# A change to a kernel

A Trainium2 kernel in raw Bass. Each change is traced through the code before it is run; then its result is given, and at the end why.

## The inputs

From the reference program:

~~~python
D_MODEL = 1024
BATCH = 1
SEQ = 1024
DEPTH = 2
GRID_W = 64
CTX_LEN = 256
RET_HEADS = 8
RET_DK = 64
RET_DV = 64
QK_WIDTH = RET_HEADS * RET_DK
RET_WIDTH = RET_HEADS * RET_DV
CONV_CH = 512
CONV_WIDTH = 31
MIX_WIDTH = RET_WIDTH + CONV_CH
D_FF = 4 * D_MODEL
CHUNK = 128
ROPE_BASE = 10000.0
LN_EPS = 1e-5
DEEPNORM_ALPHA = (2 * DEPTH) ** 0.25
DEEPNORM_BETA = (8 * DEPTH) ** -0.25
Q_OFF = 0
K_OFF = Q_OFF + QK_WIDTH
V_OFF = K_OFF + QK_WIDTH
G_OFF = V_OFF + RET_WIDTH
A_OFF = G_OFF + RET_WIDTH
B_OFF = A_OFF + CONV_CH
IN_WIDTH = B_OFF + CONV_CH
kernel_name = 'hybrid_retention_conformer_dit'
_drawn_inputs = setup_inputs
def setup_inputs(seed: int = 0) -> dict:
    key = jax.random.key(seed)
    ks = jax.random.split(key, 22)
    f32 = jnp.float32
    def nrm(k, shape, s):
        return jax.random.normal(k, shape, f32) * s
    base_rate = jnp.log(-jnp.log1p(-(2.0 ** (-5.0 - jnp.arange(RET_HEADS, dtype=f32)))))
    v_scale = jnp.ones((IN_WIDTH,), f32).at[V_OFF:G_OFF].set(DEEPNORM_BETA)
    return {
        'x': nrm(ks[0], (BATCH, SEQ, D_MODEL), 1.0),
        'c': nrm(ks[1], (BATCH, D_MODEL), 1.0),
        'ctx': nrm(ks[2], (BATCH, CTX_LEN, D_MODEL), 1.0),
        'c_ctx': nrm(ks[3], (D_MODEL,), 1.0),
        'w_ada': nrm(ks[4], (DEPTH, D_MODEL, 6 * D_MODEL), 0.5 * D_MODEL ** -0.5),
        'b_ada': nrm(ks[5], (DEPTH, 6 * D_MODEL), 0.01),
        'w_in': nrm(ks[6], (DEPTH, D_MODEL, IN_WIDTH), D_MODEL ** -0.5) * v_scale,
        'ret_log_rate_fwd': base_rate + nrm(ks[7], (DEPTH, RET_HEADS), 0.1),
        'ret_log_rate_bwd': base_rate + nrm(ks[8], (DEPTH, RET_HEADS), 0.1),
        'ret_gn_w': 1.0 + nrm(ks[9], (DEPTH, RET_WIDTH), 0.02),
        'ret_gn_b': nrm(ks[10], (DEPTH, RET_WIDTH), 0.02),
        'conv_w': nrm(ks[11], (DEPTH, CONV_WIDTH, CONV_CH), CONV_WIDTH ** -0.5),
        'conv_b': nrm(ks[12], (DEPTH, CONV_CH), 0.02),
        'conv_ln_w': 1.0 + nrm(ks[13], (DEPTH, CONV_CH), 0.02),
        'conv_ln_b': nrm(ks[14], (DEPTH, CONV_CH), 0.02),
        'w_out': nrm(ks[15], (DEPTH, MIX_WIDTH, D_MODEL), DEEPNORM_BETA * MIX_WIDTH ** -0.5),
        'ln1_w': 1.0 + nrm(ks[16], (DEPTH, D_MODEL), 0.02),
        'ln1_b': nrm(ks[17], (DEPTH, D_MODEL), 0.02),
        'w_ff1': nrm(ks[18], (DEPTH, D_MODEL, D_FF), D_MODEL ** -0.5),
        'w_ff2': nrm(ks[19], (DEPTH, D_FF, D_MODEL), DEEPNORM_BETA * D_FF ** -0.5),
        'ln2_w': 1.0 + nrm(ks[20], (DEPTH, D_MODEL), 0.02),
        'ln2_b': nrm(ks[21], (DEPTH, D_MODEL), 0.02),
    }
def setup_inputs(seed=0):
    import zlib
    import numpy as np
    out = dict(_drawn_inputs(seed))
    spreads = {}
    factors = {'b_ada': 6.312,
     'ret_log_rate_fwd': 22.648,
     'ret_log_rate_bwd': 22.712,
     'ret_gn_w': 41.925,
     'ret_gn_b': 41.938,
     'conv_b': 8.0,
     'conv_ln_w': 34.129,
     'conv_ln_b': 34.402}
    for name, (base, spread) in spreads.items():
        noise = np.random.default_rng([zlib.crc32(name.encode()), seed]).standard_normal(out[name].shape)
        drawn = base * np.exp(spread * noise) if base else spread * noise
        out[name] = jnp.asarray(drawn.astype(out[name].dtype))
    for name, factor in factors.items():
        out[name] = (out[name] * factor).astype(out[name].dtype)
    return out
~~~

## The kernel

This version passes the check below. Parts that the changes do not touch are left out, as marked.

~~~python
from contextlib import ExitStack
import numpy as np
import concourse.bass as bass
from concourse import mybir
from concourse.alu_op_type import AluOpType as ALU
F32 = mybir.dt.float32
F32R = mybir.dt.float32r
ACT = mybir.ActivationFunctionType
AX = mybir.AxisListType
P = 128
D = 1024
KT = D // P
DEPTH = 2
CTX_TILES, LAT_TILES = 2, 8
NT = CTX_TILES + LAT_TILES
NTOK = NT * P
HEADS, DK = 8, 64
PAIRS = HEADS // 2
CONV = 512
TAPS = 31
# ... lines 21 to 26 left out
K_SCALE = DK ** -0.5
UNIT = 1024
BLK = 256
NBLK = FF // BLK
# ... lines 31 to 36 stand in the diff
def chunks_of(layer):
    lat = [(CTX_TILES, 4), (CTX_TILES + 4, 4)]
    return ([(0, CTX_TILES)] if layer < DEPTH - 1 else []) + lat
# ... lines 40 to 46 stand in the diff
ADA_OWN = list(range(ADA_FIRST, 6))
ADA_PIECES_FIRST = ADA_FIRST * KT
ADA_PIECES_OWN = len(ADA_OWN) * KT
# ... lines 50 to 55 stand in the diff
    steps = []
# ... lines 57 to 72 stand in the diff
    finished, stored, pause, consumed, fetches = [], [], 3, False, [5]
    def load_units(count):
        for u, _ in loads[:count]:
            plan.append(("load", u))
# ... lines 77 to 82 left out
    while n < len(steps) or posts or len(valued) < PAIRS * len(tiles) or pieces or finished or stored:
# ... lines 84 to 106 left out
        else:
            late = n > len(steps) + 1
            following = [x for x in ready if x not in scored][:1]
            for x in following:
                plan.append(("scores", *x, late))
                scored.add(x)
            for p, t in now:
                plan.append(("values", p, t, late))
# ... lines 115 to 121 stand in the diff
                if t == run_order(layer, p)[-1]:
                    taps.append((p, 0))
            plan.append(("evac", evacs[0]))
# ... lines 125 to 144 stand in the diff
            ct, a = taps.pop(0)
            b = a
            while b < len(chain) and room > 0:
                room -= P * chunks_of(layer)[chain[b][1]][1] // 2
# ... lines 149 to 156 left out
        elif pieces:
# ... lines 158 to 161 left out
            if k == KT - 1:
                finished.append(s)
                pause = 2
        if n == 3:
            plan.append(("masks",))
# ... lines 167 to 172 stand in the diff
    dist = i[None, :] - i[:, None]
    cols = np.stack([-(i + 1), -(P - i), -(P - 1 - i), -i], axis=1)
    inv = np.power(f(10000.0), -(np.arange(DK // 4, dtype=f) / f(DK // 4))).astype(f)
# ... lines 176 to 180 left out
    rope = np.stack([np.concatenate([one, cos]), np.concatenate([0 * one, sin])], axis=1)
    rope = rope.reshape(NT, P, 2, DK // 2).transpose(1, 0, 2, 3)
    const = np.concatenate([np.eye(P, dtype=f), -np.maximum(dist, 0), -np.maximum(-dist, 0), cols], axis=1)
    return {"const_cols": np.ascontiguousarray(const, dtype=f),
            "const_rope": np.ascontiguousarray(rope, dtype=f)}
def layer_counts(l):
# ... lines 187 to 192 stand in the diff
        1: "kdec_done mask_arg mask_exp zero_set",
        2: "dec_op one_added",
# ... lines 195 to 198 left out
    }
    counts = {name: k for k, names in each.items() for name in names.split()}
# ... lines 201 to 211 stand in the diff
    for name in "h_done relu_done h_sq h_high h_split".split():
        counts[name] = hidden
    for name in "y_done y_gated y_read".split():
# ... lines 215 to 218 left out
def build(nc, x, c, ctx, c_ctx, w_ada, b_ada, w_in, rate_f, rate_b, gn_w, gn_b, conv_w, conv_b,
          cln_w, cln_b, w_out, ln1_w, ln1_b, w_ff1, w_ff2, ln2_w, ln2_b, const_cols, const_rope, out):
    es = ExitStack()
    with es:
# ... lines 223 to 229 left out
        g_d = nc.dram_tensor("gate_rows", (DEPTH, NTOK, 512), F32, kind="Internal").ap()
        cv_d = nc.dram_tensor("conv_columns", (DEPTH, 4, P, NTOK), F32, kind="Internal").ap()
        x_d = nc.dram_tensor("residual_rows", (LAT_TILES * P, D), F32, kind="Internal").ap()
# ... lines 233 to 236 left out
        x_hi, x_lo = x_hl[:, 0], x_hl[:, 1]
# ... lines 238 to 259 left out
        ident = keep(P)
# ... lines 261 to 280 left out
        X = work[:, XA:YA].rearrange("p (t d) -> p t d", d=D)
# ... lines 282 to 286 left out
        v_sb = m(NT, P)
        qk_t = m(NT, 2, P)
        rope = m(NT, 2, DK // 2)
        qk_raw = m(2, 2 * P)
        qk_rot = m(2, 2 * P)
        rot_tmp = m(2 * P)
        v_dec = m(2 * P)
        g_out = m(2, P)
# ... lines 295 to 307 left out
        rows = y(2, 512)
# ... lines 309 to 322 left out
        banks = [es.enter_context(nc.psum_tensor(f"bank{i}", [P, 512], F32)) for i in range(8)]
        ps_proj = banks[0:PROJ_BANKS]
        ps_tr, ps_u = banks[4][:, 0:2 * P], banks[4][:, 2 * P:]
# ... lines 326 to 341 left out
        S = {name: sem(name) for name in counts}
        S.update({name: [sem(f"{name}{i}") for i in range(2)] for name in pairs})
        def counted_before(l):
            base = {name: 0 for name in S}
            for before in range(l):
                for part in layer_counts(before):
                    for name, count in part.items():
                        base[name] += count
# ... lines 350 to 355 stand in the diff
            if u < IN_UNITS:
                kind, i = group = group_of_unit(u)
                if kind == "AB":
                    at = (5, 4)[u - UNIT_OF[group]] * 512 + i * P
                    return [(slice(0, UNIT), w_in[l, :, at:at + P].rearrange("(k p) n -> p k n", p=P))]
                parts = []
                for kk in range(2):
                    k = 2 * (u - UNIT_OF[group]) + kk
                    w = w_in[l, k * P:(k + 1) * P, :]
                    src = w[:, 0:4 * 512].rearrange("p (s c) -> p s c", s=4)[:, :, i * P:(i + 1) * P]
# ... lines 366 to 386 left out
        def slot(s, part):
            if s < 4:
                return (w_hi, w_lo)[part][:, s, :]
            return (h_hi, h_lo)[part][:, :, :].rearrange("p a b -> p (a b)")[:, (s - 4) * UNIT:(s - 3) * UNIT]
# ... lines 391 to 396 left out
        def unit_released(eng, l, u):
            s0 = BEFORE[l]
            if u < IN_UNITS:
                kind, i = group = group_of_unit(u)
                part = u - UNIT_OF[group]
# ... lines 402 to 408 stand in the diff
                if part < 3:
                    eng.wait_ge(w_used, 18 * l + 12 + 3 * g + part + 1)
                else:
                    eng.wait_ge(S["z_done"], s0["z_done"] + (g + 1) * len(tiles_of(l)))
# ... lines 413 to 443 left out
        def split_low(pool, l, u):
# ... lines 445 to 447 left out
            nc.gpsimd.tensor_tensor(slot(s, 1), raw[:, un % 2, :], slot(s, 0).bitcast(F32), ALU.subtract).then_inc(w_ready, 1)
        def three_passes(out_ps, hi, lo, whi, wlo, first, last):
# ... lines 450 to 456 stand in the diff
                if first_tile and k % 2 == 0:
# ... lines 458 to 465 stand in the diff
        def in_chunks(l, which):
            chunks = chunks_of(l)
# ... lines 468 to 510 left out
        def ln_source_ready(eng, l, which, t_last):
            if which:
                eng.wait_ge(S["ln1_done"], BEFORE[l]["ln1_done"] + tiles_of(l).index(t_last) + 1)
            elif l:
                eng.wait_ge(S["ln2_done"], BEFORE[l - 1]["ln2_done"] + tiles_of(l - 1).index(t_last) + 1)
            else:
                eng.wait_ge(x_in[[CTX_TILES - 1, CTX_TILES + 3, NT - 1].index(t_last)], 16)
        def conv_ranges(l):
            lat = 2 * REACH + CTX_TILES * P
            runs = [(CTX_TILES * P, 512, lat), (CTX_TILES * P + 512, 512, lat + 512)]
# ... lines 521 to 528 stand in the diff
        block = es.enter_context(nc.Block())
        @block.sync
        def _(sp):
            sp.dma_start(ident, const_cols[:, 0:P]).then_inc(const_in, 16)
# ... lines 533 to 570 left out
            for l in range(DEPTH):
# ... lines 572 to 583 left out
                sp.dma_start(dist, const_cols[:, P:3 * P].rearrange("p (a b) -> p a b", b=P)).then_inc(S["rope_in"], 16)
                sp.dma_start(rope, const_rope).then_inc(S["rope_in"], 16)
# ... lines 586 to 627 stand in the diff
                            sp.wait_ge(S["conv_op"], s0["conv_op"] + (ct + 1) * TAPS * R)
                            c0 = conv_ranges(l)[0][0]
                            sp.dma_start(cv_d[l, ct, :, c0:], acc[:, c0:]).then_inc(S["cv_st"], 16)
# ... lines 631 to 641 left out
                def residual(j):
# ... lines 643 to 646 left out
                    if l:
                        src = x_d[(t - CTX_TILES) * P:(t - CTX_TILES + 1) * P, :]
                    elif t < CTX_TILES:
                        src = ctx[0, t * P:(t + 1) * P, :]
                    else:
                        src = x[0, (t - CTX_TILES) * P:(t - CTX_TILES + 1) * P, :]
# ... lines 653 to 659 stand in the diff
                    if j == 4:
                        modulation(l, 1, S["mod2_in"])
                    sp.wait_ge(S["mix_a"], s0["mix_a"] + j - 1)
                    gates_of(j)
# ... lines 664 to 706 left out
        def _(pe):
# ... lines 708 to 717 left out
            def transpose_step(l, which, j):
# ... lines 719 to 725 left out
                for i in range(n):
                    mm = nc.tensor.transpose(tr_bank(which, j)[:, i * P:(i + 1) * P], X[:, t0 + i, k * P:(k + 1) * P], ident)
                mm.then_inc(S["tr_in"], 1)
            for l in range(DEPTH):
# ... lines 730 to 744 stand in the diff
                    s, cols = slot_of(l, u), slice(t0 * P, (t0 + nt) * P)
                    if t == run_order(l, p)[0]:
                        pe.wait_ge(w_ready, l * LAYER_UNITS + u + 1)
                    for k in range(KT):
                        if kind == "B" and p == 0:
                            pe.wait_ge(S["split_in"], s0["split_in"] + KT * t + k + 1)
                        wc, o = slice(k * P, (k + 1) * P), out_ps[:, 0:nt * P]
                        nc.tensor.matmul(o, slot(s, 0)[:, wc], x_hi[:, k, cols], start=k == 0, stop=False)
                        nc.tensor.matmul(o, slot(s, 0)[:, wc], x_lo[:, k, cols], start=False, stop=False)
                        mm = nc.tensor.matmul(o, slot(s, 1)[:, wc], x_hi[:, k, cols], start=False, stop=k == KT - 1)
# ... lines 755 to 764 left out
                for a in plan:
                    if a[0] == "proj":
                        i = a[1]
# ... lines 768 to 793 stand in the diff
                        pe.wait_ge(S["qd_done"], s0["qd_done"] + r + 1)
                        if late:
                            pe.wait_ge(S["evac_q"], s0["evac_q"] + n * PAIRS)
# ... lines 797 to 799 left out
                        nc.tensor.matmul(ps_scores(r, late), qk_t[:, t, 1, :], q_diag[:, r % 2, :], start=True, stop=True).then_inc(S["score_done"], 1)
                    elif a[0] == "values":
                        _, p, t, late = a
# ... lines 803 to 814 left out
                        nc.tensor.matmul(ps_o[:, P:3 * P], qk_t[:, t, 0, :], s_diag[:, r % 2, :], start=True, stop=True).then_inc(S["val_done"], 1)
                    elif a[0] == "ada":
                        _, s, k = a
# ... lines 818 to 824 left out
                for st in range(n + 3):
                    if st < n:
                        pe.wait_ge(S["cv_in"][st % 2], s0["cv_in"] + 16 * (st // 2 + 1))
                        if st >= 2:
# ... lines 829 to 835 stand in the diff
                            pe.wait_ge(S["conv_op"], s0["conv_op"] + 4 * TAPS * len(chunks))
                        for ct in range(4):
                            mm = nc.tensor.transpose(ps_c[st % 2][:, ct * P:(ct + 1) * P], cv_in[:, st % 2, ct, :], ident)
                        mm.then_inc(S["cvt_done"], 1)
                    j = st - 2
                    if 0 <= j < n:
# ... lines 842 to 845 left out
                        for k in range(KT):
                            mm = nc.tensor.transpose(ps_m[k // 4][:, (k % 4) * P:(k % 4 + 1) * P], X[:, T[j], k * P:(k + 1) * P], ident)
# ... lines 848 to 932 left out
        def _(act):
# ... lines 934 to 955 left out
            for l in range(DEPTH):
# ... lines 957 to 962 left out
                for j in range(N_IN0):
# ... lines 964 to 967 left out
                    if l and j in (4, 12):
# ... lines 969 to 975 stand in the diff
                        split_high(act, l, a[1], None)
                    elif a[0] == "ada_load":
                        _, s, k = a
# ... lines 979 to 999 left out
                    elif a[0] == "evac":
                        i = a[1]
                        kind, p, t = steps[i]
                        ps = ps_proj[i % PROJ_BANKS]
                        if kind == "A":
# ... lines 1005 to 1037 stand in the diff
                            r64 = slice(h * DK, (h + 1) * DK)
                            last = nc.scalar.activation(kv_u[r64, t, :, :], ps_u[r64, h * P:(h + 1) * P].rearrange("p (a b) -> p a b", b=DK), ACT.Copy)
                        last.then_inc(S["u_evac"], 1)
                    elif a[0] == "scores":
                        _, p, t, late = a
# ... lines 1043 to 1049 stand in the diff
                        last.then_inc(S["qd_done"], 1)
                    elif a[0] == "values":
                        _, p, t, late = a
                        r = row_of(l, p, t)
                        act.wait_ge(S["scan_op"], s0["scan_op"] + 2 * NT * (p + 1))
                        if r >= 2:
                            act.wait_ge(S["val_done"], s0["val_done"] + r - 1)
# ... lines 1057 to 1155 left out
        def _(pool):
# ... lines 1157 to 1160 left out
            for l in range(DEPTH):
# ... lines 1162 to 1165 left out
                pool.wait_ge(S["split_in"], s0["split_in"] + N_IN0)
                if l:
# ... lines 1168 to 1191 stand in the diff
                            pool.wait_ge(S["rot_done"], s0["rot_done"] + 2 * q)
                        for e in range(2):
                            nc.gpsimd.tensor_tensor(dst[:, :, :, e], src[:, :, :, e], cos, ALU.mult).then_inc(S["rot_part"], 1)
                            nc.gpsimd.tensor_tensor(tmp[:, :, :, e], src[:, :, :, 1 - e], sin, ALU.mult).then_inc(S["rot_part"], 1)
# ... lines 1196 to 1210 stand in the diff
                        o = X[:, T[j], 0:512]
                        if j == 0:
                            pool.wait_ge(S["rows_in"], s0["rows_in"] + 32)
                        pool.wait_ge(S["gn_norm"], s0["gn_norm"] + j + 1)
                        nc.gpsimd.tensor_tensor(o, o, rows[:, 0, :], ALU.mult).then_inc(S["gn_aff"], 1)
                        pool.wait_ge(S["gn_aff"], s0["gn_aff"] + 2 * j + 1)
                        nc.gpsimd.tensor_tensor(o, o, rows[:, 1, :], ALU.add).then_inc(S["gn_aff"], 1)
# ... lines 1218 to 1274 left out
        def _(dve):
# ... lines 1276 to 1280 left out
            def ada_bias(s):
                dve.wait_ge(ada_used, KT * (s + 1))
                dve.wait_ge(bias_in, 64 * max(s + 1, ADA_FIRST))
                for q in range(4):
                    row = ada_bias_rows(s, q)
                    last = nc.vector.tensor_tensor(row, ada_bank(s)[32 * q:32 * q + 2, 0:2 * P], row, ALU.add)
# ... lines 1287 to 1313 left out
            for l in range(DEPTH):
                s0, T = BEFORE[l], tiles_of(l)
                n = len(T)
                for s in range(0 if l else ADA_FIRST):
                    dve.wait_ge(mod_turned, s + 1)
                    turned = banks[s][:, 0:2 * P].rearrange("p (b q r) -> p b q r", b=2, r=32)[:, :, :, 0:2].rearrange("p b q c -> p c q b")
# ... lines 1320 to 1327 left out
                nc.vector.memset(u_t[:, :, 0:REACH], 0.0)
                mid = REACH + CTX_TILES * P
# ... lines 1330 to 1336 stand in the diff
                B_ORDER = [1, 0] + list(range(NT - 1, CTX_TILES - 1, -1))
                for a in plan:
                    if a[0] == "evac" and steps[a[1]][0] == "A":
                        i = a[1]
# ... lines 1341 to 1347 stand in the diff
                        nc.vector.tensor_tensor(u_t[:, ct % 2, at:at + nt * P], ps_proj[i % PROJ_BANKS][:, 0:nt * P], sig[:, 0:nt * P], ALU.mult).then_inc(S["glu_done"], 1)
                    elif a[0] == "ada_row":
                        ada_bias(a[1])
                    elif a[0] == "masks":
# ... lines 1352 to 1355 left out
                        for h in range(HEADS):
                            link(nc.vector.tensor_scalar(masks[:, h, :], dist[:, 1, :], decay[:, 1, h:h + 1], None, ALU.mult))
                            last = nc.vector.scalar_tensor_tensor(masks[:, h, :], dist[:, 0, :], decay[:, 0, h:h + 1], masks[:, h, :], ALU.mult, ALU.add)
# ... lines 1359 to 1383 left out
                    elif a[0] == "values":
# ... lines 1385 to 1395 left out
                        for h in range(2):
                            last = nc.vector.scalar_tensor_tensor(both[:, h, :], by_dir[:, h, 0, :], q_dec[:, 2 * p + h, 0:1], both[:, h, :], ALU.mult, ALU.add)
# ... lines 1398 to 1420 left out
                                nc.vector.tensor_scalar(acc_ps, taps_in, wcol, cb[:, ct:ct + 1], ALU.mult, ALU.add).then_inc(S["conv_op"], 1)
# ... lines 1422 to 1424 left out
                                nc.vector.scalar_tensor_tensor(into, taps_in, wcol, acc_ps, ALU.mult, ALU.add).then_inc(S["conv_op"], 1)
# ... lines 1426 to 1447 left out
                def low_part(j):
                    dve.wait_ge(S["mix_hi"], s0["mix_hi"] + j + 1)
                    cols = slice(T[j] * P, (T[j] + 1) * P)
                    for half in range(2):
                        last = nc.vector.tensor_tensor(x_lo[:, 4 * half:4 * half + 4, cols], banks[half][:, :].rearrange("p (a b) -> p a b", b=P),
# ... lines 1453 to 1583 left out
~~~

## The check

Each version is built for the chip and then run in the instruction-level simulator with its race detector on. The run must end, and the outputs must be finite and agree with the reference within bounds. A version can fail by a data race, a semaphore race, a deadlock, NaN or inf, wrong values, a read of memory that it has not written, or a refusal by the build. The simulator fills memory that was never written with NaN and refuses most reads of bytes that still belong to an earlier tile.

## Change 1, to the kernel above

~~~diff
--- before.py
+++ after.py
@@ -31,6 +31,7 @@
 RING = 6
 IN_UNITS, OUT_UNITS = 24, 8
 LAYER_UNITS = IN_UNITS + OUT_UNITS + 4 * NBLK
+FIRST_ROWS = 2
 UT = REACH + CTX_TILES * P + 2 * REACH + LAT_TILES * P + REACH
 def tiles_of(layer):
     return list(range(0 if layer < DEPTH - 1 else CTX_TILES, NT))
@@ -40,7 +41,8 @@
 def run_order(layer, i):
     runs = list(range(len(chunks_of(layer))))
     return runs[1:] + runs[:1] if layer == 0 and i else runs
-GROUPS = [("AB", 0), ("AB", 1), ("Q", 0), ("AB", 2), ("Q", 1), ("AB", 3), ("Q", 2), ("Q", 3)]
+GROUPS = [("AB", 0), ("AB", 1), ("Q", 0), ("AB", 2), ("Q", 1), ("Q", 2), ("AB", 3), ("Q", 3)]
+IN_HALVES = (3,)
 UNIT_OF = {group: sum(2 if kind == "AB" else 4 for kind, _ in GROUPS[:i]) for i, group in enumerate(GROUPS)}
 PROJ_BANKS = 3
 ADA_FIRST = 2
@@ -50,6 +52,8 @@
 def conv_chain(layer):
     lat = len(chunks_of(layer)) - 2
     return [(tap, r) for r in (*range(lat, lat + 2), *range(lat)) for tap in range(TAPS)]
+def last_kind(group):
+    return "G" if group[1] in IN_HALVES else "Q"
 def mix_in_plan(layer):
     tiles = tiles_of(layer)
     runs = len(chunks_of(layer))
@@ -57,16 +61,18 @@
     for kind, i in GROUPS:
         if kind == "AB":
             steps += [(half, i, r) for r in run_order(layer, i) for half in "BA"]
+        elif i in IN_HALVES:
+            steps += [("K", i, t) for t in range(NT)] + [("G", i, t) for t in tiles]
         else:
             steps += [(kind, i, t) for t in range(NT)]
     def last_step(u):
         group = max((g for g in GROUPS if UNIT_OF[g] <= u), key=UNIT_OF.get)
-        kind = group[0] if group[0] == "Q" else "BA"[u - UNIT_OF[group]]
+        kind = last_kind(group) if group[0] == "Q" else "BA"[u - UNIT_OF[group]]
         return max(n for n, st in enumerate(steps) if st[:2] == (kind, group[1]))
     loads = [(u, 0 if u < RING else last_step(u - RING)) for u in range(4, IN_UNITS + 4)]
     chain = conv_chain(layer)
     group_end = {last_step(UNIT_OF[g] + (1 if g[0] == "AB" else 3)) for g in GROUPS}
-    plan, evacs, posts, ready = [], list(range(len(steps))), [i for i, st in enumerate(steps) if st[0] == "Q"], []
+    plan, evacs, posts, ready = [], list(range(len(steps))), [i for i, st in enumerate(steps) if st[0] in "QKG"], []
     scored, valued, scanned, evac_at, taps = set(), set(), set(), {}, []
     n = 0
     pieces = [(s, k) for s in (() if layer else ADA_OWN) for k in range(KT)]
@@ -115,7 +121,7 @@
                 valued.add(ready.pop(0))
         while evacs and evacs[0] <= n:
             kind, p, t = steps[evacs[0]]
-            if kind == "Q" and p and t in tiles and (p - 1, t) not in valued:
+            if kind in "QK" and p and t in tiles and (p - 1, t) not in valued:
                 break
             if kind == "A":
                 assert all(ct > p - 2 for ct, _ in taps)
@@ -125,20 +131,22 @@
             evac_at[evacs.pop(0)] = n
         if n < len(steps):
             load_units(behind)
-        short = n < len(steps) and steps[n][0] != "Q" and chunks_of(layer)[steps[n][2]][1] < 4
+        short = n < len(steps) and steps[n][0] in "AB" and chunks_of(layer)[steps[n][2]][1] < 4
         k = 0
         while posts and k < 2 and evac_at.get(posts[0], n) < n - short:
             kind, p, t = steps[posts[0]]
             plan.append(("post", posts.pop(0)))
             k += 1
-            if t == NT - 1:
+            if t == NT - 1 and kind in "QK":
                 plan.append(("scan", p))
                 assert not p or all((p - 1, u) in valued for u in tiles)
-                ready += [(p, u) for u in tiles]
+                ready += [(p, u) for u in tiles if kind == "Q"]
+            if kind == "G":
+                ready.append((p, t))
         room = 6 * 2 * P
         if n + 1 < len(steps):
             kind, _, t = steps[n + 1]
-            room = 7 * 2 * P // (1 if t in tiles else 2) if kind == "Q" else 3 * P * chunks_of(layer)[t][1]
+            room = 7 * 2 * P // (1 if kind == "Q" and t in tiles else 2) if kind in "QKG" else 3 * P * chunks_of(layer)[t][1]
         if n < len(steps) and steps[n][0] == "A":
             room -= 2 * P
         while taps and room > 0:
@@ -167,6 +175,17 @@
         n += 1
     assert not taps and not loads
     return steps, plan
+def step_counts(layer, steps):
+    tiles = tiles_of(layer)
+    def before(counted):
+        return [sum(counted(*st) for st in steps[:i]) for i in range(len(steps) + 1)]
+    return {
+        "B": before(lambda kind, i, t: kind == "B"),
+        "A": before(lambda kind, i, t: kind == "A"),
+        "rope": before(lambda kind, i, t: kind in "QKG"),
+        "kv": before(lambda kind, i, t: kind in "QK"),
+        "gate": before(lambda kind, i, t: kind == "G" or kind == "Q" and t in tiles),
+        "turned": before(lambda kind, i, t: kind in "QKG" and t in tiles)}
 def shape_constants():
     f = np.float32
     i = np.arange(P, dtype=f)
@@ -187,6 +206,7 @@
     n = len(tiles_of(l))
     runs = len(chunks_of(l))
     conv_steps, q_tiles, ret_steps = 4 * runs, PAIRS * NT, PAIRS * n
+    roped, turned = q_tiles + len(IN_HALVES) * n, ret_steps + len(IN_HALVES) * n
     t_in, t_mlp = (1 + runs if l else runs) * KT, runs * KT
     hidden, shares = 2 * runs * NBLK, 2 * n * NBLK
     each = {
@@ -201,11 +221,11 @@
     counts.update(
         small_in=96 if l else 32, mod2_in=64, conv_in=112, rope_in=32, rows_in=32, grow_in=32, gate_in=64, gate2_in=32, ln2_in=32, cv_st=64,
         tr_in=t_in + t_mlp, hi_in=t_in + t_mlp, mod_in=t_in + t_mlp, split_in=t_in + t_mlp, gn_aff=2 * n,
-        proj_done=2 * conv_steps + q_tiles, post_evac=ret_steps,
+        proj_done=2 * conv_steps + roped, post_evac=turned, qk_ready=roped, post_done=roped,
         sig_done=conv_steps, glu_done=conv_steps, conv_op=4 * TAPS * runs, scan_op=2 * NT * PAIRS,
-        rot_part=4 * q_tiles, rot_done=2 * q_tiles,
+        rot_part=4 * roped, rot_done=2 * roped,
         z_done=2 * n, z_read=2 * n)
-    for name in "qk_ready v_ready vdec_done u_done u_evac".split():
+    for name in "v_ready vdec_done u_evac".split():
         counts[name] = q_tiles
     for name in "evac_q qd_done sd_done score_done prob_done val_done comb_a comb_b comb_done".split():
         counts[name] = ret_steps
@@ -350,6 +370,7 @@
             return base
         BEFORE = [counted_before(l) for l in range(DEPTH)]
         PLANS = [mix_in_plan(l) for l in range(DEPTH)]
+        COUNTS = [step_counts(l, PLANS[l][0]) for l in range(DEPTH)]
         def group_of_unit(u):
             return max((g for g in GROUPS if UNIT_OF[g] <= u), key=UNIT_OF.get)
         def unit_parts(l, u):
@@ -402,7 +423,7 @@
                 if kind == "Q" and part < 3:
                     eng.wait_ge(w_used, 18 * l + 3 * i + part + 1)
                 else:
-                    last_use = ("Q" if kind == "Q" else "BA"[part], i)
+                    last_use = (last_kind(group) if kind == "Q" else "BA"[part], i)
                     eng.wait_ge(S["proj_done"], s0["proj_done"] + 1 + max(n for n, st in enumerate(PLANS[l][0]) if st[:2] == last_use))
             else:
                 g, part = (u - IN_UNITS) // 4, u % 4
@@ -450,7 +471,7 @@
             nc.tensor.matmul(out_ps, hi, whi, start=first, stop=False)
             nc.tensor.matmul(out_ps, hi, wlo, start=False, stop=False)
             return nc.tensor.matmul(out_ps, lo, whi, start=False, stop=last)
-        def project(pe, l, u0, t, out_ps, first_tile, last_tile, done, part=slice(0, 512)):
+        def project(pe, l, u0, t, out_ps, first_tile, last_tile, done, part=slice(0, 512), outer=False):
             cols = slice(t * P, (t + 1) * P)
             for k in range(KT):
                 u = u0 + k // 2
@@ -458,8 +479,12 @@
                     pe.wait_ge(w_ready, l * LAYER_UNITS + u + 1)
                 wc = slice((k % 2) * 512 + part.start, (k % 2) * 512 + part.stop)
                 s = slot_of(l, u)
-                mm = three_passes(out_ps[:, part], x_hi[:, k, cols], x_lo[:, k, cols], slot(s, 0)[:, wc], slot(s, 1)[:, wc],
-                                  k == 0, k == KT - 1)
+                whi, wlo = (slot(s, half)[:, wc] for half in range(2))
+                out = out_ps[:, part]
+                if outer:
+                    whi, wlo = (w.rearrange("p (a b) -> p a b", b=P)[:, 0::3, :] for w in (whi, wlo))
+                    out = out_ps[:, 0:2 * P].rearrange("p (a b) -> p a b", b=P)
+                mm = three_passes(out, x_hi[:, k, cols], x_lo[:, k, cols], whi, wlo, k == 0, k == KT - 1)
                 if last_tile and k in (1, 3, 5):
                     mm.then_inc(w_used, 1)
             mm.then_inc(done, 1)
@@ -521,8 +546,6 @@
             return ([(0, CTX_TILES * P, 0)] if l < DEPTH - 1 else []) + runs
         def has_query(l, t):
             return t in tiles_of(l)
-        def queries_before(l, q):
-            return sum(has_query(l, i % NT) for i in range(q))
         def row_of(l, p, t):
             T = tiles_of(l)
             return p * len(T) + T.index(t)
@@ -586,42 +609,49 @@
                 if l == 0:
                     sp.wait_ge(mod_turned, ADA_FIRST)
                     ada_bias_load(ADA_FIRST)
-                def rows_of(j):
+                def o_rows_of(j):
                     t = T[j]
                     sp.dma_start(X[:, t, 0:512], o_d[l, t * P:(t + 1) * P, :]).then_inc(S["o_in"][j % 2], 16)
+                def cv_rows_of(j):
+                    t = T[j]
                     sp.dma_start(cv_in[:, j % 2, :, :], cv_d[l, :, :, t * P:(t + 1) * P].rearrange("c p n -> p c n")).then_inc(S["cv_in"][j % 2], 16)
                 def gates_of(j):
                     t = T[j]
                     sp.dma_start(g_in[:, j % 2, :], g_d[l, t * P:(t + 1) * P, :]).then_inc(S["g_in"][j % 2], 16)
                 steps, plan = PLANS[l]
-                q = 0
+                gate_at, roped = COUNTS[l]["gate"], COUNTS[l]["rope"][-1]
+                last_post = max(a[1] for a in plan if a[0] == "post")
                 R = len(conv_ranges(l))
                 for a in plan:
                     if a[0] == "fetch":
                         fetch_behind(sp, l, a[1])
-                    if a[0] == "evac" and steps[a[1]][0] == "Q":
+                    if a[0] == "evac" and gate_at[a[1] + 1] > gate_at[a[1]]:
                         _, p, t = steps[a[1]]
-                        if has_query(l, t):
-                            sp.wait_ge(S["evac_q"], s0["evac_q"] + queries_before(l, q) + 1)
-                            sp.dma_start(g_d[l, t * P:(t + 1) * P, p * P:(p + 1) * P], g_out[:, q % 2, :]).then_inc(S["g_st"][q % 2], 16)
-                        q += 1
+                        g = gate_at[a[1]]
+                        sp.wait_ge(S["evac_q"], s0["evac_q"] + g + 1)
+                        sp.dma_start(g_d[l, t * P:(t + 1) * P, p * P:(p + 1) * P], g_out[:, g % 2, :]).then_inc(S["g_st"][g % 2], 16)
                     if a[0] == "values":
                         _, p, t, late = a
                         r = row_of(l, p, t)
                         sp.wait_ge(S["comb_done"], s0["comb_done"] + r + 1)
                         sp.dma_start(o_d[l, t * P:(t + 1) * P, p * P:(p + 1) * P], o_out[:, r % 2, :]).then_inc(S["o_st"][r % 2], 16)
-                        if r == n * (PAIRS - 1) + 2:
-                            sp.wait_ge(S["conv_op"], s0["conv_op"] + 4 * TAPS * R)
-                            sp.wait_ge(S["cv_st"], s0["cv_st"] + 64)
-                            sp.wait_ge(S["scan_op"], s0["scan_op"] + 2 * NT * PAIRS)
-                            sp.wait_ge(S["u_done"], s0["u_done"] + NT * PAIRS)
-                            for par in range(2):
-                                sp.wait_ge(S["g_st"][par], s0["g_st"] + 16 * (n * PAIRS // 2))
-                        if r - n * (PAIRS - 1) in (2, 3):
-                            sp.wait_ge(S["o_st"][r % 2], s0["o_st"] + 16 * (r // 2))
-                            rows_of(r % 2)
-                            gates_of(r % 2)
-                            sp.dma_start(rows[:, r % 2, :], (gn_w, gn_b)[r % 2][l].partition_broadcast(P)).then_inc(S["rows_in"], 16)
+                        if r - n * (PAIRS - 1) in (FIRST_ROWS, FIRST_ROWS + 1):
+                            j = r - n * (PAIRS - 1) - FIRST_ROWS
+                            if j == 0:
+                                sp.wait_ge(S["conv_op"], s0["conv_op"] + 4 * TAPS * R)
+                                sp.wait_ge(S["cv_st"], s0["cv_st"] + 64)
+                            sp.wait_ge(S["o_st"][j], s0["o_st"] + 16 * (n * (PAIRS - 1) // 2 + 1))
+                            o_rows_of(j)
+                    if a == ("post", last_post):
+                        sp.wait_ge(S["post_done"], s0["post_done"] + roped)
+                        sp.wait_ge(S["conv_op"], s0["conv_op"] + 4 * TAPS * R)
+                        sp.wait_ge(S["cv_st"], s0["cv_st"] + 64)
+                        for par in range(2):
+                            sp.wait_ge(S["g_st"][par], s0["g_st"] + 16 * (n * PAIRS // 2))
+                        for j in range(2):
+                            cv_rows_of(j)
+                            gates_of(j)
+                            sp.dma_start(rows[:, j, :], (gn_w, gn_b)[j][l].partition_broadcast(P)).then_inc(S["rows_in"], 16)
                     if a[0] == "taps":
                         _, ct, a0, a1 = a
                         if a1 == TAPS * R:
@@ -653,7 +683,8 @@
                     sp.dma_start(X[:, t, :], src).then_inc(S["res_in"][j % 2], 16)
                 for j in range(2, n):
                     sp.wait_ge(S["cvt_done"], s0["cvt_done"] + j - 1)
-                    rows_of(j)
+                    o_rows_of(j)
+                    cv_rows_of(j)
                     if j == 2:
                         for cd in range(2):
                             sp.dma_start(gate_row[:, cd, :], ada_d[l, cd, 2 * D:2 * D + 512].partition_broadcast(P)).then_inc(S["grow_in"], 16)
@@ -730,15 +761,15 @@
                 s0, T = BEFORE[l], tiles_of(l)
                 n = len(T)
                 steps, plan = PLANS[l]
-                qn, bs, as_ = ([sum(st[0] == kind for st in steps[:i]) for i in range(len(steps) + 1)] for kind in "QBA")
+                counted = COUNTS[l]
                 def project_step(i):
                     kind, p, t = steps[i]
                     out_ps = ps_proj[i % PROJ_BANKS]
-                    if kind == "Q":
+                    if kind in "QKG":
                         if (p, t) == (0, 0):
                             pe.wait_ge(S["split_in"], s0["split_in"] + N_IN0)
-                        project(pe, l, UNIT_OF["Q", p], t, out_ps[:, :], t == 0, t == NT - 1, S["proj_done"],
-                                slice(0, 512) if has_query(l, t) else slice(P, 3 * P))
+                        project(pe, l, UNIT_OF["Q", p], t, out_ps[:, :], kind != "G" and t == 0, kind != "K" and t == NT - 1, S["proj_done"],
+                                slice(P, 3 * P) if kind == "K" or not has_query(l, t) else slice(0, 512), kind == "G")
                         return
                     u = UNIT_OF["AB", p] + "BA".index(kind)
                     t0, nt = chunks_of(l)[t]
@@ -768,26 +799,31 @@
                         if i < PROJ_BANKS:
                             continue
                         j = i - PROJ_BANKS
-                        if steps[j][0] == "Q" and has_query(l, steps[j][2]):
-                            pe.wait_ge(S["evac_q"], s0["evac_q"] + queries_before(l, qn[j + 1]))
-                        elif steps[j][0] == "Q":
-                            pe.wait_ge(S["v_ready"], s0["v_ready"] + qn[j + 1])
+                        if steps[j][0] == "G" or steps[j][0] == "Q" and has_query(l, steps[j][2]):
+                            pe.wait_ge(S["evac_q"], s0["evac_q"] + counted["gate"][j + 1])
+                        elif steps[j][0] in "QK":
+                            pe.wait_ge(S["v_ready"], s0["v_ready"] + counted["kv"][j + 1])
                         elif steps[j][0] == "B":
-                            pe.wait_ge(S["sig_done"], s0["sig_done"] + bs[j + 1])
+                            pe.wait_ge(S["sig_done"], s0["sig_done"] + counted["B"][j + 1])
                         else:
-                            pe.wait_ge(S["glu_done"], s0["glu_done"] + as_[j + 1])
+                            pe.wait_ge(S["glu_done"], s0["glu_done"] + counted["A"][j + 1])
                         project_step(i)
                     elif a[0] == "post":
-                        q = qn[a[1]]
-                        pe.wait_ge(S["rot_done"], s0["rot_done"] + 2 * (q + 1))
-                        pe.wait_ge(S["vdec_done"], s0["vdec_done"] + q + 1)
-                        if q:
-                            pe.wait_ge(S["u_evac"], s0["u_evac"] + q)
-                        src = qk_rot[:, q % 2, :]
-                        if has_query(l, steps[a[1]][2]):
-                            for h in range(2):
-                                nc.tensor.transpose(ps_tr[:, h * P:(h + 1) * P], src[:, h * P:(h + 1) * P], ident)
-                        nc.tensor.matmul(ps_u[:, 0:2 * P], src[:, P:2 * P], v_dec, start=True, stop=True).then_inc(S["u_done"], 1)
+                        kind, _, t = steps[a[1]]
+                        rope_at, kv_at, turned_at = (counted[name][a[1]] for name in ("rope", "kv", "turned"))
+                        pe.wait_ge(S["rot_done"], s0["rot_done"] + 2 * (rope_at + 1))
+                        if kv_at:
+                            pe.wait_ge(S["u_evac"], s0["u_evac"] + kv_at)
+                        if turned_at:
+                            pe.wait_ge(S["post_evac"], s0["post_evac"] + turned_at)
+                        src = qk_rot[:, rope_at % 2, :]
+                        if has_query(l, t):
+                            for h in {"Q": (0, 1), "K": (1,), "G": (0,)}[kind]:
+                                mm = nc.tensor.transpose(ps_tr[:, h * P:(h + 1) * P], src[:, h * P:(h + 1) * P], ident)
+                        if kind != "G":
+                            pe.wait_ge(S["vdec_done"], s0["vdec_done"] + kv_at + 1)
+                            mm = nc.tensor.matmul(ps_u[:, 0:2 * P], src[:, P:2 * P], v_dec, start=True, stop=True)
+                        mm.then_inc(S["post_done"], 1)
                     elif a[0] == "scores":
                         _, p, t, late = a
                         r = row_of(l, p, t)
@@ -829,7 +865,7 @@
                             pe.wait_ge(S["cnorm"], s0["cnorm"] + st - 1)
                         elif st == 0:
                             pe.wait_ge(S["evac_q"], s0["evac_q"] + n * PAIRS)
-                            pe.wait_ge(S["post_evac"], s0["post_evac"] + n * PAIRS)
+                            pe.wait_ge(S["post_evac"], s0["post_evac"] + counted["turned"][-1])
                             pe.wait_ge(S["u_evac"], s0["u_evac"] + NT * PAIRS)
                             pe.wait_ge(S["prob_done"], s0["prob_done"] + n * PAIRS)
                             pe.wait_ge(S["comb_done"], s0["comb_done"] + n * PAIRS)
@@ -969,7 +1005,7 @@
                         load(l, 2 + (j > 4))
                     modulate_step(l, 0, j)
                 steps, plan = PLANS[l]
-                qn, bs, as_ = ([sum(st[0] == kind for st in steps[:i]) for i in range(len(steps) + 1)] for kind in "QBA")
+                counted = COUNTS[l]
                 R = len(conv_ranges(l))
                 for a in plan:
                     if a[0] == "load":
@@ -1005,33 +1041,36 @@
                             continue
                         act.wait_ge(S["proj_done"], s0["proj_done"] + i + 1)
                         if kind == "B":
-                            if bs[i]:
-                                act.wait_ge(S["glu_done"], s0["glu_done"] + bs[i])
+                            if counted["B"][i]:
+                                act.wait_ge(S["glu_done"], s0["glu_done"] + counted["B"][i])
                             w = chunks_of(l)[t][1] * P
                             nc.scalar.activation(sig[:, 0:w], ps[:, 0:w], ACT.Sigmoid).then_inc(S["sig_done"], 1)
                         else:
-                            q = qn[i]
-                            if q >= 2:
-                                act.wait_ge(S["rot_done"], s0["rot_done"] + 2 * (q - 1))
-                            own = slice(0 if has_query(l, t) else P, 2 * P)
-                            nc.scalar.activation(qk_raw[:, q % 2, own], ps[:, own], ACT.Copy).then_inc(S["qk_ready"], 1)
-                            if p:
-                                act.wait_ge(S["vdec_done"], s0["vdec_done"] + q - NT + 1)
-                                if t in T:
-                                    act.wait_ge(S["val_done"], s0["val_done"] + row_of(l, p - 1, t) + 1)
-                            nc.scalar.activation(v_sb[:, t, :], ps[:, 2 * P:3 * P], ACT.Copy).then_inc(S["v_ready"], 1)
-                            if has_query(l, t):
-                                stored = queries_before(l, q)
-                                if stored >= 2:
-                                    act.wait_ge(S["g_st"][q % 2], s0["g_st"] + 16 * (stored // 2))
-                                nc.scalar.activation(g_out[:, q % 2, :], ps[:, 3 * P:4 * P], ACT.Copy).then_inc(S["evac_q"], 1)
+                            rope_at, kv_at, g = (counted[name][i] for name in ("rope", "kv", "gate"))
+                            if rope_at >= 2:
+                                act.wait_ge(S["rot_done"], s0["rot_done"] + 2 * (rope_at - 1))
+                            own = slice(P if kind == "K" or not has_query(l, t) else 0, P if kind == "G" else 2 * P)
+                            nc.scalar.activation(qk_raw[:, rope_at % 2, own], ps[:, own], ACT.Copy).then_inc(S["qk_ready"], 1)
+                            if kind != "G":
+                                if p:
+                                    act.wait_ge(S["vdec_done"], s0["vdec_done"] + kv_at - NT + 1)
+                                    if t in T:
+                                        act.wait_ge(S["val_done"], s0["val_done"] + row_of(l, p - 1, t) + 1)
+                                nc.scalar.activation(v_sb[:, t, :], ps[:, 2 * P:3 * P], ACT.Copy).then_inc(S["v_ready"], 1)
+                            if kind != "K" and has_query(l, t):
+                                if g >= 2:
+                                    act.wait_ge(S["g_st"][g % 2], s0["g_st"] + 16 * (g // 2))
+                                gate = ps[:, P:2 * P] if kind == "G" else ps[:, 3 * P:4 * P]
+                                nc.scalar.activation(g_out[:, g % 2, :], gate, ACT.Copy).then_inc(S["evac_q"], 1)
                     elif a[0] == "post":
                         i = a[1]
                         kind, p, t = steps[i]
-                        q = qn[i]
-                        act.wait_ge(S["u_done"], s0["u_done"] + q + 1)
+                        act.wait_ge(S["post_done"], s0["post_done"] + counted["rope"][i] + 1)
                         if has_query(l, t):
-                            nc.scalar.activation(qk_t[:, t, :, :], ps_tr.rearrange("p (a b) -> p a b", b=P), ACT.Copy).then_inc(S["post_evac"], 1)
+                            own = {"Q": slice(0, 2), "K": slice(1, 2), "G": slice(0, 1)}[kind]
+                            nc.scalar.activation(qk_t[:, t, own, :], ps_tr.rearrange("p (a b) -> p a b", b=P)[:, own, :], ACT.Copy).then_inc(S["post_evac"], 1)
+                        if kind == "G":
+                            continue
                         if p:
                             act.wait_ge(S["scan_op"], s0["scan_op"] + 2 * NT * p)
                         for h in range(2):
@@ -1043,7 +1082,8 @@
                         r = row_of(l, p, t)
                         if r >= 2:
                             act.wait_ge(S["score_done"], s0["score_done"] + r - 1)
-                        act.wait_ge(S["post_evac"], s0["post_evac"] + r + 1)
+                        own_post = max(i for i, st in enumerate(steps) if st[0] in "QG" and st[1:] == (p, t))
+                        act.wait_ge(S["post_evac"], s0["post_evac"] + counted["turned"][own_post + 1])
                         for h in range(2):
                             r64 = slice(h * DK, (h + 1) * DK)
                             last = nc.scalar.activation(q_diag[r64, r % 2, h * P:(h + 1) * P], qk_t[r64, t, 0, :], ACT.Copy)
@@ -1168,24 +1208,25 @@
                     pool.wait_ge(x_st, 32)
                 nc.gpsimd.memset(diag_both, 0.0).then_inc(S["zero_set"], 1)
                 steps, plan = PLANS[l]
-                q = 0
+                counted = COUNTS[l]
                 for a in plan:
                     if a[0] == "load":
                         split_low(pool, l, a[1])
-                    elif a[0] == "evac" and steps[a[1]][0] == "Q":
-                        _, p, t = steps[a[1]]
+                    elif a[0] == "evac" and steps[a[1]][0] in "QKG":
+                        kind, p, t = steps[a[1]]
+                        q, kv_at = counted["rope"][a[1]], counted["kv"][a[1]]
                         if q == 0:
                             pool.wait_ge(S["rope_in"], s0["rope_in"] + 32)
                             pool.wait_ge(S["kdec_done"], s0["kdec_done"] + 1)
                         pool.wait_ge(S["qk_ready"], s0["qk_ready"] + q + 1)
                         if q >= 2:
-                            pool.wait_ge(S["u_done"], s0["u_done"] + q - 1)
+                            pool.wait_ge(S["post_done"], s0["post_done"] + q - 1)
                         src = qk_raw[:, q % 2, :].rearrange("p (h f e) -> p h f e", h=4, e=2)
                         dst = qk_rot[:, q % 2, :].rearrange("p (h f e) -> p h f e", h=4, e=2)
                         tmp = rot_tmp.rearrange("p (h f e) -> p h f e", h=4, e=2)
-                        if not has_query(l, t):
-                            src, dst, tmp = (piece[:, 2:] for piece in (src, dst, tmp))
-                        half = [P, 4 if has_query(l, t) else 2, DK // 2]
+                        heads = slice(2 if kind == "K" or not has_query(l, t) else 0, 2 if kind == "G" else 4)
+                        src, dst, tmp = (piece[:, heads] for piece in (src, dst, tmp))
+                        half = [P, heads.stop - heads.start, DK // 2]
                         cos = rope[:, t, 0, :].unsqueeze(1).to_broadcast(half)
                         sin = rope[:, t, 1, :].unsqueeze(1).to_broadcast(half)
                         if q:
@@ -1196,15 +1237,17 @@
                         pool.wait_ge(S["rot_part"], s0["rot_part"] + 4 * (q + 1))
                         nc.gpsimd.tensor_tensor(dst[:, :, :, 0], dst[:, :, :, 0], tmp[:, :, :, 0], ALU.subtract).then_inc(S["rot_done"], 1)
                         nc.gpsimd.tensor_tensor(dst[:, :, :, 1], dst[:, :, :, 1], tmp[:, :, :, 1], ALU.add).then_inc(S["rot_done"], 1)
-                        pool.wait_ge(S["v_ready"], s0["v_ready"] + q + 1)
-                        if q:
-                            pool.wait_ge(S["u_done"], s0["u_done"] + q)
+                        if kind == "G":
+                            continue
+                        pool.wait_ge(S["v_ready"], s0["v_ready"] + kv_at + 1)
+                        if kv_at:
+                            before = max(i for i in range(a[1]) if steps[i][0] in "QK")
+                            pool.wait_ge(S["post_done"], s0["post_done"] + counted["rope"][before] + 1)
                         kd = k_dec_raw if (l == DEPTH - 1 and t < CTX_TILES) else k_dec
                         by_head = [P, 2, 2, DK]
                         nc.gpsimd.tensor_tensor(v_dec.rearrange("p (h d e) -> p h d e", h=2, d=2),
                                                 v_sb[:, t, :].rearrange("p (h e) -> p h e", h=2).unsqueeze(2).to_broadcast(by_head),
                                                 kd[:, 2 * p:2 * p + 2, :].unsqueeze(3).to_broadcast(by_head), ALU.mult).then_inc(S["vdec_done"], 1)
-                        q += 1
                 for st in range(n + 1):
                     j = st - 1
                     if j >= 0:
@@ -1330,7 +1373,7 @@
                 nc.vector.memset(u_t[:, :, mid:mid + 2 * REACH], 0.0)
                 link(nc.vector.memset(u_t[:, :, UT - REACH:UT], 0.0))
                 steps, plan = PLANS[l]
-                qn, bs, as_ = ([sum(st[0] == kind for st in steps[:i]) for i in range(len(steps) + 1)] for kind in "QBA")
+                counted = COUNTS[l]
                 runs = conv_ranges(l)
                 R = len(runs)
                 F_ORDER = list(range(NT))
@@ -1341,7 +1384,7 @@
                         _, ct, r = steps[i]
                         t0, nt = chunks_of(l)[r]
                         dve.wait_ge(S["proj_done"], s0["proj_done"] + i + 1)
-                        dve.wait_ge(S["sig_done"], s0["sig_done"] + as_[i] + 1)
+                        dve.wait_ge(S["sig_done"], s0["sig_done"] + counted["A"][i] + 1)
                         if ct >= 2:
                             dve.wait_ge(S["conv_op"], s0["conv_op"] + (ct - 1) * TAPS * R)
                         at = REACH + t0 * P + (2 * REACH if t0 >= CTX_TILES else 0)
~~~

### Trace

1. The diff in order.
 - Constants: `FIRST_ROWS = 2`, `IN_HALVES = (3,)`, and `GROUPS` now ends ("Q",2), ("AB",3), ("Q",3).
 - Plan: pair 3's Q steps become NT "K" steps then n "G" steps. `last_step`, the evac break, `short`, `ready` and `room` follow.
 - `step_counts` gives prefix counts. `layer_counts` renames `u_done` to `post_done` and resizes `post_evac`, `qk_ready`, `rot_*` and `proj_done`.
 - `unit_released` and `project(outer=...)`: weight slots and the ps_proj columns.
 - SP: gate stores from `g_out`; the row loads are split. O rows go at values row FIRST_ROWS; cv, gate and `rows` loads go at the last post.
 - PE, ACT, Pool, DVE: counts, head slices, `ps_tr`, `qk_t`, `qk_rot`, `v_dec`.

2. Does the projection in halves put columns where they are read? Unit columns are q, k, v, g, each of width P. K uses `slice(P, 3 * P)`, so k and v land at their own places. G with `[:, 0::3, :]` takes q and g into `out_ps[:, 0:2 * P]`, all inside one PSUM bank. ACT reads q from `slice(0, P)` and the gate from `ps[:, P:2 * P]`. Each group is start k==0 to stop k==KT-1 in its own bank. Closed.

3. Weight release. The K pass has `first_tile` at t==0 and `last_tile` False, so w_used does not rise there. G has `last_tile` at t==NT-1 and gives the three increments. The fourth unit waits on proj_done up to the last "G" step through `last_kind`. In layer 1, G runs t=2..9, so 9 is reached. Closed.

4. Counts for layer 0 (n=10): rope 40+10=50 and turned 40+10=50, matching `roped` and `turned`. Gate counts Q 30 + G 10 = 40 = evac_q. Layer 1 (n=8): rope 48, turned 40, gate 24+8=32. v_ready and vdec_done stay at 40. proj_done gains `roped`. Closed.

5. Is `qk_t` half-written at scores? `own_post` picks the G step of (3,t), and ACT waits post_evac through turned at that step, which includes its K. Is the `ps_tr` overwrite ordered? PE waits `post_evac >= turned_at`; the ps_u overwrite waits u_evac. The v_dec overwrite on Pool waits post_done of the previous QK step. For a G, the dropped v wait is harmless because no v is touched. For `qk_rot`, q>=2 waits post_done q-1, which covers step q-2. Closed.

6. Gate stores: g%2 slots, with ACT waiting 16*(g//2) on the parity's semaphore. At g=2 that is 16, the store of g=0. The total per parity in layer 0 is 20*16=320, equal to 16*(n*PAIRS//2). Closed.

7. The o_st target for the first rows: j=0 waits 16*(3n//2+1). For n=10 that is 16*16, even rows 0..30, which includes row 30. j=1 needs odd rows up to 31, again 16. Closed as a count.

8. SP order for the new row loads. SP is one in-order program. At values row 3n+FIRST_ROWS with j==0 it does `sp.wait_ge(S["conv_op"], ... 4 * TAPS * R)` and `sp.wait_ge(S["cv_st"], ... 64)`. The 64 needs four stores `sp.dma_start(cv_d[l, ct, ...` of 16 each, issued on SP at the taps entry with `a1 == TAPS * R`. Question: is channel group 3's last taps entry ahead of values row 3n+2 in the plan?

9. Layer 0 step indices: AB0 0..5, AB1 6..11, Q0 12..21, AB2 22..27, Q1 28..37, Q2 38..47, AB3 48..53, K3 54..63, G3 64..73. taps (3,0) is appended at the evac of AB3's last A step, n=53. The chain is 93 taps: 62 on 4-tile runs at 256 each, then 31 on the 2-tile run at 128.

10. Rooms: the next step being K or G gives 7*256//2 = 896. At n=53 the current step is A, so 896-256=640, which is 3 taps. From n=54 an 896 room takes 4 taps of 256. Fourteen steps (54..67) take 56, leaving 3 long ones. n=68 takes those 3 (768) and 1 short one. n=69..72 take 7 each, 28 in all. Two remain, taken at n=73. Channel groups 0..2 (279 taps) have finished before that: windows from AB1 to Q2 hold about 60000 and more, against 3*19840=59520, and overshoot helps. A delay there would only push group 3 later.

11. When does values row 32, (3, T[2]), enter the plan? G of t=2 is step 66. Its evac is at n=66 and its post at n=67, since `evac_at < n - short` and short is false for G. `if kind == "G": ready.append((p, t))` makes it ready at 67. The assertion at scan 3 says that pair 2 is fully valued by then, so nothing older queues ahead. (3,0) is ready at 65. A score goes one entry ahead of its values, so at one values row per iteration (3,0) falls near 66 or 67 and (3,2) near 68 to 70. The lines that form `now` are left out, so the exact iteration is not shown, but row 32 would have to lag by four or more iterations to come after the taps of n=73.

12. Consequence at that rate. SP reaches the cv_st wait near n=69 with three cv stores issued, so the semaphore stands at 48. The fourth store lies behind the wait in SP's own program. The conv_op wait might be met by DVE, which could run on, but cv_st cannot rise. SP never passes. Before the change, AB3 had closed and its taps had drained before row 3n+2, since pair 3's values became ready only after the scan at t == NT-1.

13. Layer 1 check: R=2, 62 taps, 3 at the last A step and then 4 per step, so 15 more steps. K3 has 10 steps, G3 has 8. Taps end at the fifth G step. Row 3n+2 comes near the fifth or sixth G step, so that layer is borderline; layer 0 is met first.

14. The last-post block: it too waits cv_st 64. In layer 0 the last post is at n=74, after the taps of n=73, and all gate evacs are earlier. That wait alone would be met. `post_done >= roped` depends on PE, whose posts are in plan order. Closed.

15. Remaining: PE's cvt start waits post_evac to the new total; cv_in and g_in loads are guarded by the last post. The later rows j>=2 wait cvt_done. No further fault stands out. Whether the X tile loaded early overlaps other mixer buffers turns on layout lines left out.

16. Weighing: numbers and slices close. The one open place is the early first-row load, where SP's wait on cv_st stands ahead of the SP store that would satisfy it, on the arithmetic of steps 9 to 11. It would hold on every schedule, since it lies in one queue's program order. The reservation is the hidden pacing of `now`. The forecast is a deadlock in layer 0.

Verdict before the run: it deadlocks (chance of passing: 27 in 100).

### Result

The version deadlocked.

~~~text
DeadlockException: Deadlock detected!
simulate(): machine quiescent with 7 timeline(s) still parked — deadlock:
  Core 0: PE waits for ACT, ACT waits for SP, SP waits for DVE, DVE waits for PE.
  The program has branches, so an instruction said to be still to come may never run.
  Core 0: PE is stuck at I-3775 (EventSemaphore, just before kernel.py:850): sd_done (Sem199) is 35 and must be >= 36. ACT I-11141 (Activation, kernel.py:1099) would add 1, but comes 4 instructions after I-11135, where ACT is stuck; 36 more instructions would add to it.
  Core 0: ACT is stuck at I-11135 (Activation, kernel.py:1064): g_st1 (Sem215) is 272 and must be >= 288. SP I-344 (DMACopy, kernel.py:632) would add 16, but comes 2 instructions after I-341, where SP is stuck; 18 more instructions would add to it.
  Core 0: SP is stuck at I-341 (EventSemaphore, just before kernel.py:614): conv_op (Sem188) is 363 and must be >= 372. DVE I-16411 (TensorScalarPtr, kernel.py:1468) would add 1, but comes 8 instructions after I-16399, where DVE is stuck; 256 more instructions would add to it.
  Core 0: DVE is stuck at I-16399 (EventSemaphore, just before kernel.py:1437): val_done (Sem202) is 35 and must be >= 36. PE I-3778 (Matmult, kernel.py:851) would add 1, but comes 3 instructions after I-3775, where PE is stuck; 36 more instructions would add to it.
  ... the rest is left out
~~~

## Trying a fix

Steps 8 to 12 found this: the in-order SP waits at values row 32 for work later in the plan. The message's `conv_op` 363 of 372 is the 9 taps of n=72 and n=73 in step 10; SP stops there, before the `cv_st` wait. ACT's `g_st1` 288 is the store of gate 35, also behind that wait.

~~~diff
--- before.py
+++ after.py
@@ -622,6 +622,9 @@
                 gate_at, roped = COUNTS[l]["gate"], COUNTS[l]["rope"][-1]
                 last_post = max(a[1] for a in plan if a[0] == "post")
+                after_taps = 1 + max(at for at, a in enumerate(plan) if a[0] == "taps")
+                first_at = [max(after_taps, next(at for at, a in enumerate(plan) if a[0] == "values" and row_of(l, a[1], a[2]) == n * (PAIRS - 1) + FIRST_ROWS + j))
+                            for j in range(2)]
                 R = len(conv_ranges(l))
-                for a in plan:
+                for plan_at, a in enumerate(plan):
                     if a[0] == "fetch":
                         fetch_behind(sp, l, a[1])
@@ -636,6 +639,6 @@
                         sp.wait_ge(S["comb_done"], s0["comb_done"] + r + 1)
                         sp.dma_start(o_d[l, t * P:(t + 1) * P, p * P:(p + 1) * P], o_out[:, r % 2, :]).then_inc(S["o_st"][r % 2], 16)
-                        if r - n * (PAIRS - 1) in (FIRST_ROWS, FIRST_ROWS + 1):
-                            j = r - n * (PAIRS - 1) - FIRST_ROWS
+                    for j in range(2):
+                        if plan_at == first_at[j]:
                             if j == 0:
                                 sp.wait_ge(S["conv_op"], s0["conv_op"] + 4 * TAPS * R)
~~~

Each first-row load now follows both its values row and the last taps entry, so the fourth `cv_d` store and the gate stores due before it are already issued when SP waits. The `o_st` targets stay 16*(3n/2+1), although later rows may already be stored; slot reuse likely orders their increments. The main risk is an overlap between the early X rows and buffers still used by G, because that layout is left out. Chance of passing: 73 in 100.

The patched version passed the check.

The pass confirms that both first-row loads can wait until after the last taps entry and still come early enough; the patched version was not run on a chip. The lines that order the reuse of `o_out` are left out, so that the `o_st` targets stay safe rests on the check and not on printed code. The patch cures the fault and keeps the split loads. It gives up the fixed place of `FIRST_ROWS` where the taps end later. The `post` block makes the same two waits and still relies on the last post following the taps, which step 14 counts for layer 0.

## Why change 1 failed

Each engine follows its own program order, so nothing that a wait needs, directly or through another engine, may sit behind it on the same queue. Before the change, pair 3's values rows became ready only after its scan, when the taps had drained; no printed line stated that order. The Trainium skill's "Debugging Trainium Hangs" lists unsatisfiable semaphore waits as a cause of hangs, so a chip would hang too (not run).

The trace in hindsight. The forecast was right. Steps 8 to 11 decided it by placing row 32's wait ahead of the last taps.

Step 12 is false in "SP reaches the cv_st wait": SP stops one wait earlier, on `conv_op`. Its "The conv_op wait might be met by DVE" does not hold either, since DVE is itself in the cycle through ACT's `g_st` wait, which the trace missed. The self-block on `cv_st` that it described lies behind that wait and was not reached; the patched version removes it too.

Step 11 guessed the pacing of `now`, whose lines are left out. The result agrees with it: row 32 came before the final taps.

To carry over. When a reordered plan makes rows ready earlier, check each load keyed to a fixed row: nothing that its waits need, directly or through other engines, may sit behind them on the same queue, buffer-release stores included.
